# A change to a kernel

A Trainium2 kernel in Tile. Each change is traced through the code before it is run; then its result is given, and at the end why.

## The inputs

From the reference program:

~~~python
D_MODEL = 1024
BATCH = 1
SEQ = 256
DEPTH = 2
HEAD_DIM = 64
N_MIXERS = 2
DSW_GROUPS = ((128, 1), (512, 4), (2048, 16))
DSW_N_GROUPS = len(DSW_GROUPS)
DSW_HEADS_PER_GROUP = D_MODEL // (2 * HEAD_DIM)
DSW_HEADS = DSW_N_GROUPS * DSW_HEADS_PER_GROUP
DSW_OUT_WIDTH = DSW_HEADS_PER_GROUP * HEAD_DIM
MOBA_HEADS = D_MODEL // HEAD_DIM
MOBA_BLOCK = 256
MOBA_TOPK = 3
MOBA_Q_CHUNK = 32
D_FF = 4 * D_MODEL
REL_BUCKETS = 32
REL_MAX_DISTANCE = 2048
BIAS_HEADS = max(DSW_HEADS, MOBA_HEADS)
N_A_LAYERS = (DEPTH + 1) // 2
N_B_LAYERS = DEPTH // 2
EPS = 1e-6
NEG = -1e30
SCALE = HEAD_DIM ** -0.5
N_META = 16
N_Q_HEADS = 8
N_KV_HEADS = 2
GROUP = N_Q_HEADS // N_KV_HEADS
ATTN_WIDTH = N_Q_HEADS * HEAD_DIM
KV_WIDTH = N_KV_HEADS * HEAD_DIM
WINDOW = 128
BLOCK = 128
CONV_CH = D_MODEL // 2
CONV_WIDTH = 31
N_BUCKETS = 32
MAX_DISTANCE = 128
D_FF_2 = 2816
N_EXPERTS = 8
TOP_K = 2
D_EXPERT = 1408
N_DENSE = (DEPTH + 1) // 2
N_MOE = DEPTH // 2
ALPHA = (2 * DEPTH) ** 0.25
def setup_inputs(seed=0):
    out = dict(first_inputs(seed))
    for name, value in second_inputs(seed + 1).items():
        if name != "x":
            out[name + "_2"] = value
    return out
def setup_inputs(seed=0):
    import zlib
    import numpy as np
    out = dict(_drawn_inputs(seed))
    spreads = {}
    factors = {'norm_mix': 3.956,
     'a_q_gain': 8.0,
     'a_k_gain': 8.0,
     'b_q_gain': 8.0,
     'b_k_gain': 8.0,
     'conv_b_2': 4.421,
     'conv_ln_g_2': 6.049,
     'conv_ln_b_2': 8.0,
     'sinks_2': 8.0,
     'rel_bias_2': 2.677}
    for name, (base, spread) in spreads.items():
        noise = np.random.default_rng([zlib.crc32(name.encode()), seed]).standard_normal(out[name].shape)
        drawn = base * np.exp(spread * noise) if base else spread * noise
        out[name] = __import__('jax').numpy.asarray(drawn.astype(out[name].dtype))
    for name, factor in factors.items():
        out[name] = (out[name] * factor).astype(out[name].dtype)
    return out
~~~

## The kernel

This version passes the check below. Parts that the changes do not touch are left out, as marked.

~~~python
import math
from contextlib import ExitStack
import numpy as np
import concourse.bass as bass
import concourse.tile as tile
from concourse import mybir
from concourse._compat import with_exitstack
from concourse.masks import make_identity
import concourse._compat as _compat
def _warn_once_fixed(msg, *args, **kwargs):
    kwargs.pop("level", None)
    pass
# ... lines 13 to 19 left out
F = mybir.dt.float32
FR = mybir.dt.float32r
BF = mybir.dt.bfloat16
I32 = mybir.dt.int32
U32 = mybir.dt.uint32
AF = mybir.ActivationFunctionType
OP = mybir.AluOpType
AX = mybir.AxisListType
D = 1024
S = 256
M = 16
L = M + S
HD = 64
NEG = -1e30
ALPHA = 4 ** 0.25
KF = 0.703952253
KT = 4
# ... lines 37 to 48 stand in the diff
def _bucket(d, most):
    n = np.maximum(d, 0)
    nf = np.maximum(n, 1).astype(np.float32)
# ... lines 52 to 73 left out
class Metered:
    def __init__(self, engine, cost):
        self.engine, self.cost, self.time = engine, cost, 0.0
# ... lines 77 to 87 left out
def _vector_cost(name, a, k):
    ts = [t for t in list(a) + list(k.values()) if hasattr(t, "shape")]
    return max(0.2, (0.13 if name == "scalar_tensor_tensor" else 0.08) + max(map(_elements, ts)) / 960)
class Weights:
    def __init__(self, nc, vector, pool, parts):
        self.nc, self.vector, self.parts = nc, vector, parts
        self.rings = [(pool, RAWB, [])]
        self.plan, self.raw, self.hl = [], {}, {}
        self.loaded = self.split = self.piece = self.used = self.live = 0
    def add(self, w, rows, c0, cols, width=CW, whole=False):
        for c in range(c0, c0 + cols, width):
            cw = min(width, c0 + cols - c)
            kg = KT * CW // width
            for k in range(0, rows // 128, kg):
                self.plan.append((w, k, min(kg, rows // 128 - k), c, cw, whole))
# ... lines 103 to 111 left out
            t = pool.tile([128, KT * CW], F, name="raw", bufs=bufs)
# ... lines 113 to 124 left out
        _, _, kt, _, cw, whole = self.plan[i]
# ... lines 126 to 136 left out
        self.vector.tensor_tensor(lo, r, hi.bitcast(F), op=OP.subtract)
# ... lines 138 to 164 left out
def two_stacks_kernel(ctx: ExitStack, tc: tile.TileContext, tables,
# ... lines 166 to 172 left out
    consts = ctx.enter_context(tc.tile_pool(name="consts", bufs=1))
    state = ctx.enter_context(tc.tile_pool(name="state", bufs=1))
    raws = ctx.enter_context(tc.tile_pool(name="raws", bufs=RAWB))
    parts = ctx.enter_context(tc.tile_pool(name="parts", bufs=HB))
    work = ctx.enter_context(tc.tile_pool(name="work", bufs=2))
    psum = ctx.enter_context(tc.tile_pool(name="psum", bufs=1, space=bass.MemoryType.PSUM))
    dram = ctx.enter_context(tc.tile_pool(name="dram", bufs=1, space=bass.MemoryType.DRAM))
    ctx.enter_context(tc.manual_schedule())
    V, A, T, G = Metered(nc.vector, _vector_cost), nc.scalar, Metered(nc.tensor, _product_cost), nc.gpsimd
    W = Weights(nc, V, raws, parts)
# ... lines 183 to 185 left out
    win = [w_in[0], w_in[1]]
    wap, wcp, wout = [w_attn_proj[0], w_attn_proj[1]], [w_conv_proj[0], w_conv_proj[1]], [w_out[0], w_out[1]]
# ... lines 188 to 195 left out
    W.add(wo[0], 512, 0, D, D)
    W.add(w1[0], D, 0, 4096)
    W.add(w2[0], 4096, 0, D)
    for c in B_COLS:
        W.add(b_qkv, D, c, 512)
    W.add(wo[1], D, 0, D, D)
    W.add(w1[1], D, 0, 4096)
    W.add(w2[1], 4096, 0, D)
# ... lines 204 to 207 left out
                wt.add(mg[e], D, c, cw)
                wt.add(mu[e], D, c, cw)
            wt.add(md[e], 1408, 0, D)
# ... lines 211 to 218 stand in the diff
        if l == 0:
            for c in range(0, 2816, CW):
                cw = min(CW, 2816 - c)
                W.add(fg, D, c, cw)
                W.add(fu, D, c, cw)
            W.add(fd, 2816, 0, D)
        else:
            expert_plan(W)
    pend, bg, side, lanes = [], [], [], []
    clock, steps = [0], [2]
    weights = [W]
    marks, last = {}, [0.0]
    ahead, behind = [AHEAD], [BEHIND]
    def mark(*key):
        marks[key] = clock[0]
    def since(*key, lag=1):
        return key in marks and clock[0] - marks[key] >= lag
    def lane(units, ready, first, second, rate=lambda: 1):
        todo, held = list(units), []
# ... lines 238 to 246 left out
    def tick(n=1):
        clock[0] += 1
        for _ in range(steps[0]):
# ... lines 250 to 259 left out
        V.time = max(V.time, T.time - behind[0])
        still = T.time == last[0]
        for turn in range(4):
            before = V.time
# ... lines 264 to 270 left out
    def wait(f):
        while not f():
            tick()
    def later(f, n=1):
        pend.append((clock[0] + n, f))
# ... lines 276 to 278 left out
    def every(g):
        later(lambda: next(g, "end") == "end" or every(g))
    def flush():
        while pend:
            tick(0)
# ... lines 284 to 291 left out
    def wstat_rows(w, rows, X, ready, evac):
        nk = rows // 128
        acc = [psum.tile([128, 512], F, name="acc", bufs=4) for _ in range(4)]
        for k in range(0, nk, 2):
            kt, cw, ws = weights[0].get(w, k, 0)
            for j in range(kt):
                wait(lambda: ready(k + j))
# ... lines 299 to 309 left out
    def wstat(w, rows, c0, cols, X, n, evac, nt=1, fine=0):
# ... lines 311 to 319 left out
                            acc[m] = psum.tile([128, 512], F, name="acc", bufs=4)
# ... lines 321 to 330 left out
    def xstat(w, rows, c, X, toks, evac, nt=1):
        acc = {}
        nk = rows // 128
        for k in range(0, nk, KT):
            kt, cw, ws = weights[0].get(w, k, c)
            for tt in range(toks):
                if k == 0:
                    acc[tt] = psum.tile([128, 512], F, name="acc", bufs=4)
                o = acc[tt][:, :cw]
                ts = slice(tt * 128, tt * 128 + 128)
                for j in range(kt):
                    xh, xl = X(k + j)
                    hi, lo = ws[j]
                    T.matmul(o, lhsT=xh[:, ts], rhs=hi, start=(k + j == 0), stop=False)
                    T.matmul(o, lhsT=xh[:, ts], rhs=lo, start=False, stop=False)
                    T.matmul(o, lhsT=xl[:, ts], rhs=hi, start=False, stop=(k + j == nk - 1))
                    if toks == 1 and j == 1 and kt > 2:
                        tick(nt)
                if k + kt == nk:
                    evac(tt, o)
                if tt == toks - 1:
                    weights[0].done()
# ... lines 353 to 358 stand in the diff
    xin = p1.tile([128, 2, 1536], F, name="v")[:, :, :D]
    for t in range(2):
# ... lines 361 to 364 left out
    for i, gn in enumerate((a_q_gain, a_k_gain, b_q_gain, b_k_gain)):
        A.dma_start(pa[32 + i:33 + i].rearrange("o (s d) -> o s d", s=2),
                    bass.AP(tensor=gn.tensor, offset=gn.offset, ap=[[64, 1], [0, 2], [1, 64]]))
    W.load()
    rel1 = consts.tile([33, 24], F, name="rel1")
    G.dma_start(rel1[0:32], rel_bias)
    rel2 = consts.tile([33, 8], F, name="rel2")
# ... lines 372 to 374 left out
    iot = consts.tile([128, 128], F, name="iot")
    G.iota(iot, pattern=[[1, 128]], base=0, channel_multiplier=0, allow_small_or_imprecise_dtypes=True)
    before = consts.tile([128, 128], BF, name="before")
    G.memset(before, 1.0)
    G.affine_select(before, before, pattern=[[1, 128]], compare_op=OP.is_gt, fill=0.0, base=0, channel_multiplier=-1)
    ones = consts.tile([128, 128], BF, name="ones")
    G.memset(ones, 1.0)
    onesd = consts.tile([128, 128], F, name="onesd")
# ... lines 383 to 387 left out
        p = psum.tile([128, 512], F, name="st", bufs=3)
# ... lines 389 to 392 left out
            p = psum.tile([128, 512], F, name="st", bufs=3)
# ... lines 394 to 396 left out
    def bias_tables():
        for i, (r, h0, nh, o, n) in enumerate((
# ... lines 399 to 403 left out
            p = psum.tile([128, 512], F, name="st", bufs=3)
            T.matmul(p[:nh, :n], lhsT=r[:, h0:h0 + nh], rhs=hot[:33, :n], start=True, stop=True)
            t = p1.tile([128, 384], F, name="pT", bufs=5)
            A.activation(t[:nh, :n], p[:nh, :n], AF.Copy)
# ... lines 408 to 412 left out
    def skew(i, h0, nh, off, n, rows=128):
        a = scr[i][:]
        w = a.ap[0][0]
# ... lines 416 to 423 stand in the diff
            r0 = (0, 8, 16, 32, 48, 64)[i]
            v = a.rearrange("(k p) -> k p", p=128) if i < 2 else a.rearrange("l (k p) -> (l k) p", p=128)
# ... lines 426 to 431 left out
        G.dma_start(sinkb, bass.AP(tensor=sinks.tensor, offset=sinks.offset, ap=[[0, 128], [1, 16]]))
        rt = p1.tile([128, 384], F, name="pT", bufs=5)[:, :64]
        G.dma_start(rt.rearrange("p (k e) -> p k e", k=8), router[0].rearrange("(k p) e -> p k e", p=128))
        yield
        yield
        p = psum.tile([128, 512], F, name="st", bufs=3)
        T.transpose(p[:, :104], pb, ident[:104, :104])
        for l in range(2):
# ... lines 440 to 446 stand in the diff
            G.dma_start(mt[i], meta_tokens[:, 256 * i:256 * i + 256])
        yield
        yield
        p = psum.tile([128, 512], F, name="st", bufs=3)
        for k in range(8):
            T.transpose(p[:, k * M:k * M + M], mt[k // 2][:, k % 2 * 128:k % 2 * 128 + 128], ident[:M, :M])
        V.tensor_copy(h[:, :, 0:M], p[:, :8 * M].rearrange("p (k t) -> p k t", k=8))
        yield
    def temp(n):
        return work.tile([128, L], F, name="tmp", bufs=6)[:, :n]
    def split_into(hi, lo, src):
        A.activation(hi, src, AF.Copy)
        V.tensor_tensor(lo, src, hi.bitcast(F), op=OP.subtract)
    def rsqrt(xt, y, a):
        V.tensor_scalar(y.bitcast(I32), xt.bitcast(I32), -0.5, float(0x5f1ffff9), op0=OP.mult, op1=OP.add)
        s, c = -1.0, 2.38924456
        for i in range(3):
            V.tensor_tensor(a, y, y, op=OP.mult)
            V.scalar_tensor_tensor(a, a, s, xt, op0=OP.mult, op1=OP.mult)
            V.scalar_tensor_tensor(y, a, c, y, op0=OP.add, op1=OP.mult)
            s, c = -0.5 * KF * KF, 1.5
    def falling(a):
        d = [list(i) for i in a.ap]
        st, n = d[-1]
        return bass.AP(tensor=a.tensor, offset=a.offset + st * (n - 1), ap=d[:-1] + [[-st, n]])
# ... lines 472 to 478 left out
    def new_x():
        return (state.tile([128, 8, L + 2], FR, name="xhi"), state.tile([128, 8, L + 2], FR, name="xlo"))
    def sel_x(xt, a, b):
        return lambda k: (xt[0][:, k, a:b], xt[1][:, k, a:b])
    class Rms:
        def __init__(self, g0):
            self.g0 = g0
            self.x = new_x()
            self.sum = state.tile([128, L], F, name="sum2")[:, :S]
        def add(self, k):
            self.take(k)
            self.square(k)
# ... lines 491 to 504 left out
        def end(self):
            p = psum.tile([128, 512], F, name="st", bufs=3)
            T.matmul(p[:, :S], lhsT=onesd, rhs=self.sum, start=True, stop=True)
            self.ms = state.tile([128, L], F, name="sum1")[:, :S]
            V.tensor_scalar(self.ms, p[:, :S], 1e-6, None, op0=OP.add)
        def token_major(self):
            p = psum.tile([128, 512], F, name="st", bufs=3)
# ... lines 512 to 524 left out
            self.r2 = state.tile([128, L], F, name="mean")[:, :S]
            V.scalar_tensor_tensor(self.r2, y, KF * KF, y, op0=OP.mult, op1=OP.mult)
    class Norm:
        def __init__(self, beta, c0, g0, b0):
            self.beta, self.c0, self.n, self.g0, self.b0 = beta, c0, L - c0, g0, b0
            self.x = new_x()
            for j, p0 in ((L, g0), (L + 1, b0)):
                split_into(self.x[0][:, :, j], self.x[1][:, :, j], parb[:, p0:p0 + 8])
            self.s1 = state.tile([128, L], F, name="sum1")[:, :self.n]
            self.s2 = state.tile([128, L], F, name="sum2")[:, :self.n]
            self.ready = 0
        def col(self, p0, k):
            return parb[:, p0 + k:p0 + k + 1]
        def hk(self, k):
            return h[:, k, self.c0:]
# ... lines 540 to 557 left out
            p = psum.tile([128, 512], F, name="st", bufs=3)
# ... lines 559 to 568 left out
        def add(self, k):
            hk = self.hk(k)
            hi, lo = self.x[0][:, k, self.c0:L], self.x[1][:, k, self.c0:L]
            g = self.col(self.g0, k)
            A.activation(hi, hk, AF.Copy, scale=g)
            V.scalar_tensor_tensor(lo, hk, g, hi.bitcast(F), op0=OP.mult, op1=OP.subtract)
            if k == 0:
                A.activation(self.s2, hk, AF.Square)
            else:
                sq = temp(self.n)
                A.activation(sq, hk, AF.Square)
                V.tensor_tensor(self.s1, h[:, 0, self.c0:] if k == 1 else self.s1, hk, op=OP.add)
                V.tensor_tensor(self.s2, self.s2, sq, op=OP.add)
        def end(self):
            n = self.n
            p = psum.tile([128, 512], F, name="st", bufs=3)
            T.matmul(p[:, :n], lhsT=onesd, rhs=self.s1, start=True, stop=True)
            q = psum.tile([128, 512], F, name="st", bufs=3)
            T.matmul(q[:, :n], lhsT=onesd, rhs=self.s2, start=True, stop=True)
            self.mean = state.tile([128, L], F, name="mean")[:, :n]
            self.y = state.tile([128, L], F, name="rstd")[:, :n]
            msq = temp(n)
            A.activation(msq, p[:, :n], AF.Square)
            A.activation(self.mean, p[:, :n], AF.Copy)
            v = temp(n)
            V.scalar_tensor_tensor(v, q[:, :n], 1e-5, msq, op0=OP.add, op1=OP.subtract)
            rsqrt(v, self.y, temp(n))
            mark("norm")
        def fix(self, raw, n, o=None, p=128):
            t = temp(n)[:p]
            V.scalar_tensor_tensor(t, self.mean[:p], raw[:, n:n + 1], raw[:, :n], op0=OP.mult, op1=OP.subtract)
            o = t if o is None else o
            V.scalar_tensor_tensor(o, t, -KF, self.y[:p], op0=OP.mult, op1=OP.mult)
            return o, raw[:, n + 1:n + 2]
        def normalise(self, x2):
            g, b = [self.col(self.g0, k) for k in range(8)], [self.col(self.b0, k) for k in range(8)]
            for s in range(10):
                if s < 8:
                    hk = self.hk(s)
                    V.tensor_tensor(hk, hk, self.mean, op=OP.subtract)
                    V.scalar_tensor_tensor(hk, hk, KF, self.y, op0=OP.mult, op1=OP.mult)
                k = s - 1
                if 0 <= k < 8:
                    hk = self.hk(k)
                    if x2:
                        A.activation(x2[0][:, k, self.c0:], hk, AF.Identity, scale=g[k], bias=b[k])
                    A.activation(hk, hk, AF.Identity, scale=g[k], bias=b[k])
                k = s - 2
                if k >= 0 and x2:
# ... lines 618 to 623 stand in the diff
        if i < 3:
            G.dma_start(lgs[0][:, :, i, 0:128], skew(i, 0, 8, 128, 128))
# ... lines 626 to 629 left out
    def first_layer(l, rms, pool):
# ... lines 631 to 656 left out
        def qk(g, i, dst):
# ... lines 658 to 660 left out
            def evac(tt, acc):
                accs.append(acc)
                sq = pool.tile([128, 512], F, name="zn", bufs=3)
# ... lines 664 to 667 left out
            def norm():
# ... lines 669 to 677 left out
            def turn(tt, zn):
                p = psum.tile([128, 512], F, name="st", bufs=3)
                for b in range(4):
                    T.transpose(p[:, b * 128:b * 128 + 128], zn[:, b * 128:b * 128 + 128], ident)
                o = dst[:, :, tt * 128:tt * 128 + 128]
                A.activation(o if i else falling(o), p.rearrange("p (i t) -> p i t", i=4), AF.Copy,
                             scale=gs[:, i:i + 1])
                mark("qk", g, i, tt)
# ... lines 686 to 699 left out
            sp[u] = p = psum.tile([128, 512], F, name="st", bufs=3)
# ... lines 701 to 750 left out
        lanes.append(lane([(i, g) for i in range(nH) for g in range(nG)], lambda u: since("p", u[0]), turns, turned,
                          lambda: free() - len([1 for u in sp if u[0] != "t"])))
# ... lines 753 to 755 left out
        for g in range(3 if l == 0 else 2):
            if g == 2:
                wait(lambda: since("s", 7, 0, lag=0))
# ... lines 759 to 763 left out
        nrm = Rms(16 + 8 * l)
# ... lines 765 to 783 left out
        wstat(w1[l], D, 0, 4096, sel_x(nrm.x, M, L), S, relu2, fine=1)
# ... lines 785 to 808 left out
    nrm = first_layer(0, rms, p1)
    pool.close()
    with ExitStack() as ph:
        pool = ph.enter_context(tc.tile_pool(name="p2", bufs=1))
        rms = first_ffn(0, nrm, lambda: Rms(8), pool)
    with ExitStack() as ph:
        pool = ph.enter_context(tc.tile_pool(name="p3", bufs=1))
        nrm = first_layer(1, rms, pool)
    with ExitStack() as ph:
        pool = ph.enter_context(tc.tile_pool(name="p4", bufs=1))
        norm = first_ffn(1, nrm, lambda: EmbNorm(1.0, 0, 0, 8), pool)
    def second_layer(l, norm, pool):
        first = l == 0
        c0 = 0 if first else M
        n = L - c0
        gx = pool.tile([128, 4, L + 30], F, name="gx")
# ... lines 825 to 831 stand in the diff
        v = pool.tile([128, 3, 128], F, name="v2")
        Lg = pool.tile([128, 8, 418], F, name="Lg2")
        marks.clear()
        V.memset(gx[:, :, 0:30], 0.0)
# ... lines 836 to 842 left out
        if first:
# ... lines 844 to 852 left out
        def prepare():
# ... lines 854 to 857 left out
            for m in range(4):
                while not since("raw", 4 + m):
                    yield
                _, b = norm.fix(graw[:, m], L, gx[:, m, 30:])
# ... lines 862 to 867 left out
        def raw(dst, a=0):
            def f(m, acc):
                A.activation(dst[:, m, a:a + acc.shape[1]], acc, AF.Copy)
                mark("raw", m)
# ... lines 872 to 877 left out
        wait(lambda: since("h"))
# ... lines 879 to 899 left out
            p = psum.tile([128, 512], F, name="st", bufs=3)
# ... lines 901 to 907 left out
            p = psum.tile([128, 512], F, name="st", bufs=3)
# ... lines 909 to 927 left out
        Xq = lambda k: (h[:, k, c0:],)
# ... lines 929 to 946 left out
            p = psum.tile([128, 512], F, name="st", bufs=3)
# ... lines 948 to 962 left out
            sp[i] = p = psum.tile([128, 512], F, name="st", bufs=3)
# ... lines 964 to 1014 left out
        def meta():
            p = psum.tile([128, 512], F, name="st", bufs=3)
# ... lines 1017 to 1031 left out
            p = psum.tile([128, 512], F, name="st", bufs=3)
# ... lines 1033 to 1037 left out
            p = psum.tile([128, 512], F, name="st", bufs=3)
# ... lines 1039 to 1042 left out
            for s in range(2):
                V.tensor_copy(falling(O[64 * s:64 * s + 64, :, 0:M].rearrange("p (g m) t -> p g m t", g=2)),
                              pv_[:, :, s])
            yield
        bg.append(v_turn())
        if first:
            bg.append(meta())
        lanes.append(lane(range(8), lambda i: since("t", i) and not bg, pv, pv_out))
# ... lines 1051 to 1070 stand in the diff
        mark("sig")
        def ae(m, acc):
# ... lines 1073 to 1088 stand in the diff
        alo = pool.tile([128, 22, L], FR, name="alo")
        x2 = (pool.tile([128, 8, L], FR, name="x2h"), pool.tile([128, 8, L], FR, name="x2l"))
        marks.clear()
        graw = pool.tile([128, 2, 4, L + 2], F, name="graw")
        def prepare():
            while not since("norm", lag=NLAG):
                yield
            yield from norm.normalise(x2)
            mark("h")
            for m in range(4):
                while not since("raw", 1, m):
                    yield
                t, b = norm.fix(graw[:, 0, m], L)
                A.activation(t, t, AF.Silu, bias=b)
# ... lines 1103 to 1116 left out
        wait(lambda: since("h"))
        for c in range(CW, 2816, CW):
# ... lines 1119 to 1122 left out
            def ue(m, acc):
                t = temp(L)
                V.tensor_tensor(t, sg[:, m], acc, op=OP.mult)
                split_into(ahi[:, c // 128 + m], alo[:, c // 128 + m], t)
            wstat(fg, D, c, cw, X2, L, ge, fine=c == CW)
            wstat(fu, D, c, cw, X2, L, ue)
        wait(lambda: not bg)
        nrm = Norm(ALPHA, 0, 48, 64)
        wstat(fd, 2816, 0, D, lambda k: (ahi[:, k], alo[:, k]), L, nrm.evac)
        return nrm
    with ExitStack() as ph:
        pool = ph.enter_context(tc.tile_pool(name="p5", bufs=1))
        norm = second_layer(0, norm, pool)
# ... lines 1136 to 1235 stand in the diff
            for t in range(2):
                for i in range(2):
# ... lines 1238 to 1269 stand in the diff
            def ge(_, acc):
                su[0] = pool.tile([128, 512], F, name="su", bufs=2)[:, :acc.shape[1]]
                A.activation(su[0], acc, AF.Silu)
            def ue(c):
                def f(_, acc):
                    n = acc.shape[1]
                    a = pool.tile([128, 512], F, name="a", bufs=2)[:, :n]
                    V.tensor_tensor(a, su[0], acc, op=OP.mult)
                    def turn():
                        q = psum.tile([128, 512], F, name="acc", bufs=4)
                        for j in range(n // 128):
                            T.transpose(q[:, 128 * j:128 * j + 128], a[:, 128 * j:128 * j + 128], ident)
                        j0 = c // 128
                        split_into(aTh[:, j0:j0 + n // 128], aTl[:, j0:j0 + n // 128],
                                   q[:, :n].rearrange("p (j s) -> p j s", s=128))
                    later(turn, 2)
                return f
# ... lines 1287 to 1302 stand in the diff
            for c in (0, 512):
                xstat(md[e], 1408, c, lambda k: (aTh[:, k], aTl[:, k]), 1, de(c))
        for _ in gather(0):
# ... lines 1306 to 1320 stand in the diff
    with tc.If(most > 128):
        again = Weights(nc, V, raws, parts)
        expert_plan(again)
# ... lines 1324 to 1329 stand in the diff
        for j in range(2):
            V.bn_stats(bs[:, t, j], yt[:, t, 512 * j:512 * j + 512])
# ... lines 1332 to 1335 left out
    rsqrt(v1, r1, pool.tile([128, 2], F, name="a1"))
    V.tensor_scalar(r1, r1, KF, None, op0=OP.mult)
    for t in range(2):
        for j in range(2):
            o = yt[:, t, 512 * j:512 * j + 512]
            V.tensor_scalar(o, o, mv[:, t, 0:1], r1[:, t:t + 1], op0=OP.subtract, op1=OP.mult)
            V.tensor_tensor(o, o, grow[:, 512 * j:512 * j + 512], op=OP.mult)
            V.tensor_tensor(o, o, brow[:, 512 * j:512 * j + 512], op=OP.add)
# ... lines 1344 to 1350 left out
def kernel(**inputs):
# ... lines 1352 to 1357 left out
    for name, a in [("tables", distance_tables())] + [(n, np.ascontiguousarray(inputs[n])) for n in _INS]:
        arrays[f"in_{name}_dram"] = a
        args.append(nc.dram_tensor(f"in_{name}_dram", a.shape, _mybir.dt.from_np(a.dtype), kind="ExternalInput").ap())
    for i, (shape, dtype) in enumerate(_OUTS):
        dt = _mybir.dt.from_np(np.dtype(dtype))
        args.append(nc.dram_tensor(f"out_{i}_dram", shape, dt, kind="ExternalOutput").ap())
# ... lines 1364 to 1367 left out
~~~

## The check

Each version is built for the chip and then run in the instruction-level simulator with its race detector on. The run must end, and the outputs must be finite and agree with the reference within bounds. A version can fail by a data race, a semaphore race, a deadlock, NaN or inf, wrong values, a read of memory that it has not written, or a refusal by the build. The simulator fills memory that was never written with NaN and refuses most reads of bytes that still belong to an earlier tile. Tile gives a tile its slot at its first write; tiles of one tag take their slots in the order in which the code first writes them, while other ready work may be reordered; a deadlock over slots is found when the kernel is built. The race detector takes semaphore waits and drains, with what follows from them, as order. Queue order serves between TensorE's matmuls and transposes, except in the row-tile case below; on another engine it does not order a compute instruction's write after an earlier compute instruction's read, whatever the distance. It also counts as data races, when nothing orders them, two engines on one PSUM bank and 32-partition quadrant, reads included; two matmuls from different row tiles of one tiling mode into one bank and quadrant; and two Pool instructions in which different Q7 cores both read or both write the same 16 partitions, the cores being counted from each operand's start partition. A wait on an engine's compute instruction covers its earlier compute instructions. Most reads of SBUF or PSUM bytes last written under another tensor's name are refused, padding included.

## Change 1, to the kernel above

~~~diff
--- before.py
+++ after.py
@@ -37,12 +37,12 @@
 CW = 512
 PT = 2
 RAWB = 4
+RAWB2 = 2
 HB = 6
 VL = 383
 RATE = 2
 NLAG = 4
 AHEAD = -1.0
-GW = 2048
 MIX = (-1, 2)
 BEHIND = 2.0
 CT = 3
@@ -211,8 +211,7 @@
     for l in range(2):
         W.add(win[l], D, 768, 1024)
         W.add(win[l], D, 0, 768, whole=True)
-        W.add(win[l], D, 1792, GW, whole=True)
-        W.add(win[l], D, 1792 + GW, 2048 - GW)
+        W.add(win[l], D, 1792, 2048, whole=True)
         W.add(wap[l], 512, 0, D, whole=True)
         W.add(wcp[l], 512, 0, D, whole=True)
         W.add(wout[l], D, 0, D)
@@ -353,6 +352,8 @@
                 tick(nt)
     ident = consts.tile([128, 128], F, name="ident")
     make_identity(nc, ident)
+    identr = consts.tile([128, 128], FR, name="identr")
+    nc.vector.tensor_copy(identr, ident)
     h = state.tile([128, 8, L], F, name="h")
     pool = ctx.enter_context(ExitStack())
     p1 = pool.enter_context(tc.tile_pool(name="p1", bufs=1))
@@ -416,8 +417,8 @@
         return bass.AP(tensor=a.tensor, offset=a.offset + h0 * w + off, ap=[[1, rows], [w, nh], [1, n]])
     parb = consts.tile([128, 104 + 248], F, name="parb")
     sinkb = consts.tile([128, 16], F, name="sinkb")
-    rth = consts.tile([128, 64], FR, name="rth")
-    rtl = consts.tile([128, 64], FR, name="rtl")
+    rg = consts.tile([128, 8, 9], F, name="rg")
+    rsum = consts.tile([128, 2, 8], F, name="rsum")
     def late_params():
         pb = p1.tile([128, 384], F, name="pT", bufs=5)[:104, :128]
         for i, (a, n) in enumerate(((emb_ln_g, 8), (emb_ln_b, 8), (ln1_g, 16), (ln1_b, 16), (ln2_g, 16), (ln2_b, 16))):
@@ -440,7 +441,16 @@
             T.transpose(p[:, 104 + 124 * l:228 + 124 * l], dwr[:, l], ident[:124, :124])
         V.tensor_copy(parb, p[:, :352])
         yield
-        split_into(rth, rtl, rt)
+        rt = rt.rearrange("p (k e) -> p k e", k=8)
+        V.memset(rg[:, :, 8:9], 1.0 / D)
+        V.tensor_tensor(rg[:, :, 0:8], rt, parb[:, 24:32, None].to_broadcast([128, 8, 8]), op=OP.mult)
+        V.tensor_tensor(rt, rt, parb[:, 40:48, None].to_broadcast([128, 8, 8]), op=OP.mult)
+        V.tensor_reduce(rsum[:, 0], rg[:, :, 0:8].rearrange("p k e -> p e k"), AX.X, OP.add)
+        V.tensor_reduce(rsum[:, 1], rt.rearrange("p k e -> p e k"), AX.X, OP.add)
+        yield
+        p = psum.tile([128, 512], F, name="st", bufs=3)
+        T.matmul(p[:, :16], lhsT=onesd, rhs=rsum, start=True, stop=True)
+        V.tensor_scalar(rsum, p[:, :16].rearrange("p (t e) -> p t e", t=2), float(D), None, op0=OP.mult)
         yield
         mt = [p1.tile([128, 384], F, name="pT", bufs=5)[:M, :256] for _ in range(4)]
         for i in range(4):
@@ -618,6 +628,30 @@
                     V.tensor_tensor(x2[1][:, k, self.c0:], self.hk(k), x2[0][:, k, self.c0:].bitcast(F),
                                     op=OP.subtract)
                 yield
+    class LastNorm(Norm):
+        def __init__(self, beta, c0, g0, b0):
+            self.beta, self.c0, self.n, self.g0, self.b0 = beta, c0, L - c0, g0, b0
+            self.ready = 0
+            self.sums = psum.tile([128, 512], F, name="o", bufs=1)
+            self.turned = {}
+        def add(self, k):
+            sq = temp(S)
+            A.activation(sq, self.hk(k), AF.Square)
+            later(lambda: self.turn(k, sq), 1 + k // 4)
+        def turn(self, k, sq):
+            j = k // 4
+            for t in range(2):
+                if (j, t) not in self.turned:
+                    nm, bufs = ("acc", 4) if j else ("st", 3)
+                    self.turned[j, t] = psum.tile([128, 512], F, name=nm, bufs=bufs)
+                ts = slice(128 * t, 128 * t + 128)
+                hk = self.hk(k)[:, ts]
+                c = 16 * t
+                T.matmul(self.sums[:, c:c + 9], lhsT=hk, rhs=rg[:, k], start=(k + t == 0), stop=(k == 7),
+                         skip_group_check=True)
+                T.matmul(self.sums[:, c + 9:c + 10], lhsT=sq[:, ts], rhs=onesd[:, 0:1], start=False, stop=(k == 7),
+                         skip_group_check=True)
+                T.transpose(self.turned[j, t][:, k % 4 * 128:k % 4 * 128 + 128], hk, ident)
     lgs = {}
     def fill_bias(i):
         mark("bias", i)
@@ -825,7 +859,7 @@
         cv = pool.tile([128, 4, L], F, name="cv")
         graw = pool.tile([128, 8, L + 2], F, name="graw")
         sga = pool.tile([128, 8, L], F, name="sga")
-        sgc = pool.tile([128, 8, L], F, name="sgc")
+        sgc = graw
         qT = pool.tile([128, 4, L], F, name="qT")
         kT = pool.tile([128, 2, 274], F, name="kT")
         vT = pool.tile([128, L], F, name="vT")
@@ -1051,20 +1085,11 @@
         lanes.append(lane(range(8), lambda i: since("p", i) and not bg, turns, turned))
         lanes.append(lane(range(8), lambda i: since("s", i), exps, shares))
         lanes.append(lane(range(8), lambda i: True, score, biased))
-        xd = new_x()
-        def divide():
-            for k in range(8):
-                split_into(xd[0][:, k, c0:L], xd[1][:, k, c0:L], h[:, k, c0:])
-                yield
-            mark("xd")
-        if GW < 2048:
-            bg.append(divide())
         def gates(m, acc):
             raw(*((sga, c0) if m < 8 else (sgc, c0)))(m % 8, acc)
-        wstat(win[l], D, 1792, GW, Xq, n, gates)
-        if GW < 2048:
-            wait(lambda: since("xd", lag=0))
-            wstat(win[l], D, 1792 + GW, 2048 - GW, sel_x(xd, c0, L), n, lambda m, acc: gates(m + GW // 128, acc))
+        wstat(win[l], D, 1792, 1024, Xq, n, gates)
+        wait(lambda: since("gx", 3, lag=0))
+        wstat(win[l], D, 2816, 1024, Xq, n, lambda m, acc: gates(m + 8, acc))
         wait(lambda: not (bg or lanes))
         for t in (sga, sgc):
             A.activation(t[:, :, c0:L], t[:, :, c0:L], AF.Sigmoid)
@@ -1073,16 +1098,16 @@
             V.tensor_tensor(sga[:, m, c0:L], acc, sga[:, m, c0:L], op=OP.mult)
         wstat(wap[l], 512, 0, D, lambda k: (O[:, k, c0:],), n, ae, fine=1)
         wait(lambda: since("cu", lag=0))
-        xm = (pool.tile([128, 8, L], FR, name="xmh"), pool.tile([128, 8, L], FR, name="xml"))
+        xm = new_x() if not first else (pool.tile([128, 8, L], FR, name="xmh"), pool.tile([128, 8, L], FR, name="xml"))
         def ce(m, acc):
             u = temp(n)
-            V.tensor_tensor(u, acc, sgc[:, m, c0:], op=OP.mult)
+            V.tensor_tensor(u, acc, sgc[:, m, c0:L], op=OP.mult)
             V.tensor_tensor(u, u, sga[:, m, c0:L], op=OP.add)
-            split_into(xm[0][:, m, c0:], xm[1][:, m, c0:], u)
+            split_into(xm[0][:, m, c0:L], xm[1][:, m, c0:L], u)
         wstat(wcp[l], 512, 0, D, lambda k: (cv[:, k, c0:],), n, ce)
         ahead[0], behind[0] = AHEAD, BEHIND
-        nrm = Norm(ALPHA, c0, 16 + 8 * l, 32 + 8 * l)
-        wstat(wout[l], D, 0, D, lambda k: (xm[0][:, k, c0:], xm[1][:, k, c0:]), n, nrm.evac, fine=1)
+        nrm = (Norm if first else LastNorm)(ALPHA, c0, 16 + 8 * l, 32 + 8 * l)
+        wstat(wout[l], D, 0, D, lambda k: (xm[0][:, k, c0:L], xm[1][:, k, c0:L]), n, nrm.evac, fine=1)
         return nrm
     def second_ffn(norm, pool):
         ahi = pool.tile([128, 22, L], FR, name="ahi")
@@ -1136,100 +1161,119 @@
     with ExitStack() as ph:
         pool = ph.enter_context(tc.tile_pool(name="p6", bufs=1))
         norm = second_ffn(norm, pool)
+    keep = ctx.enter_context(tc.tile_pool(name="p7", bufs=1))
+    yt = keep.tile([128, 2, D], F, name="yt")
+    sel = keep.tile([128, 2, 8], F, name="sel")
+    comb = keep.tile([128, 2, 8], F, name="comb")
+    rk = keep.tile([128, 2, 8], F, name="rk")
+    cnt = keep.tile([128, 1], I32, name="cnt")
+    def rows_of(pool, a, b):
+        r = []
+        for n, v in (("grow", a), ("brow", b)):
+            r.append(pool.tile([128, D], F, name=n))
+            A.dma_start(r[-1], bass.AP(tensor=v.tensor, offset=v.offset + D, ap=[[0, 128], [1, D]]))
+        return r
     with ExitStack() as ph:
-        pool = ph.enter_context(tc.tile_pool(name="p7", bufs=1))
+        pool = ph.enter_context(tc.tile_pool(name="p8", bufs=1))
+        grow, brow = rows_of(pool, ln1_g, ln1_b)
         norm = second_layer(1, norm, pool)
-    pool = ctx.enter_context(tc.tile_pool(name="p8", bufs=1))
-    yt = pool.tile([128, 2, D], F, name="yt")
-    grow = pool.tile([128, D], F, name="grow")
-    brow = pool.tile([128, D], F, name="brow")
-    for t, a in ((grow, ln2_g), (brow, ln2_b)):
-        A.dma_start(t, bass.AP(tensor=a.tensor, offset=a.offset + D, ap=[[0, 128], [1, D]]))
-    p = psum.tile([128, 512], F, name="acc", bufs=4)
-    for k in range(8):
-        xh, xl = norm.x[0][:, k, M:], norm.x[1][:, k, M:]
-        ks = slice(8 * k, 8 * k + 8)
-        T.matmul(p[:8, :S + 2], lhsT=rth[:, ks], rhs=xh, start=(k == 0), stop=False)
-        T.matmul(p[:8, :S + 2], lhsT=rth[:, ks], rhs=xl, start=False, stop=False)
-        T.matmul(p[:8, :S + 2], lhsT=rtl[:, ks], rhs=xh, start=False, stop=(k == 7))
-    tick()
-    tick()
-    norm.end()
-    sel = pool.tile([128, 2, 8], F, name="sel")
-    comb = pool.tile([128, 2, 8], F, name="comb")
-    rk = pool.tile([128, 2, 8], F, name="rk")
-    cnt = pool.tile([128, 1], I32, name="cnt")
-    def route():
-        lraw = pool.tile([8, S + 2], F, name="lraw")
-        V.tensor_copy(lraw, p[:8, :S + 2])
-        t, b = norm.fix(lraw, S, p=8)
-        V.tensor_scalar(t, t, b, None, op0=OP.add)
-        yield
-        q = psum.tile([128, 512], F, name="st", bufs=3)
-        for i in range(2):
-            T.transpose(q[:, 8 * i:8 * i + 8], t[:, 128 * i:128 * i + 128], ident[:8, :8])
-        lg = pool.tile([128, 2, 8], F, name="lg")
-        V.tensor_copy(lg, q[:, :16].rearrange("p (t e) -> p t e", t=2))
-        yield
-        m8 = pool.tile([128, 2, 8], F, name="m8")
-        i8 = pool.tile([128, 2, 8], U32, name="i8")
-        for i in range(2):
-            V.max(m8[:, i], lg[:, i])
-        yield
-        for i in range(2):
-            V.max_index(i8[:, i], m8[:, i], lg[:, i])
-        gt = pool.tile([128, 2, 4], F, name="gt")
-        V.tensor_tensor(gt[:, :, 0], m8[:, :, 1], m8[:, :, 0], op=OP.subtract)
-        A.activation(gt[:, :, 1], gt[:, :, 0], AF.Exp)
-        yield
-        f8 = pool.tile([128, 2, 2], F, name="f8")
-        V.tensor_copy(f8, i8[:, :, 0:2])
-        V.tensor_scalar(gt[:, :, 0], gt[:, :, 1], 1.0, None, op0=OP.add)
-        yield
-        s2 = pool.tile([128, 2, 2, 8], F, name="s2")
-        for i in range(2):
-            for j in range(2):
-                V.tensor_scalar(s2[:, i, j], iot[:, 0:8], f8[:, i, j:j + 1], None, op0=OP.is_equal)
-        V.tensor_tensor(sel, s2[:, :, 0], s2[:, :, 1], op=OP.add)
-        sb = pool.tile([128, 2, 8], BF, name="sb")
-        V.tensor_copy(sb, sel)
-        yield
-        q = psum.tile([128, 512], F, name="st", bufs=3)
-        T.matmul(q[:, 0:8], lhsT=before, rhs=sb[:, 0], start=True, stop=True)
-        T.matmul(q[:, 8:16], lhsT=ones, rhs=sb[:, 0], start=True, stop=False)
-        T.matmul(q[:, 8:16], lhsT=before, rhs=sb[:, 1], start=False, stop=True)
-        T.matmul(q[:, 16:24], lhsT=ones, rhs=sb[:, 0], start=True, stop=False)
-        T.matmul(q[:, 16:24], lhsT=ones, rhs=sb[:, 1], start=False, stop=True)
-        V.tensor_copy(rk, q[:, :16].rearrange("p (t e) -> p t e", t=2))
-        yield
-        V.reciprocal(gt[:, :, 2], gt[:, :, 0])
-        V.tensor_tensor(gt[:, :, 3], gt[:, :, 1], gt[:, :, 2], op=OP.mult)
-        for i in range(2):
-            V.tensor_scalar(comb[:, i], s2[:, i, 0], gt[:, i, 2:3], None, op0=OP.mult)
-            V.scalar_tensor_tensor(comb[:, i], s2[:, i, 1], gt[:, i, 3:4], comb[:, i], op0=OP.mult, op1=OP.add)
-        mc = pool.tile([128, 1], F, name="mc")
-        V.tensor_reduce(mc, q[:, 16:24], AX.X, OP.max)
-        V.tensor_copy(cnt, mc)
-        yield
-    nm = norm.normalise(None)
-    for _ in route():
-        next(nm, 0)
-    for _ in nm:
-        pass
-    th = new_x()
-    hth, htl = (t.rearrange("p a b -> p (a b)")[:, :2 * D].rearrange("p (t d) -> p t d", t=2) for t in th)
-    for j in range(2):
-        for t in range(2):
-            q = psum.tile([128, 512], F, name="acc", bufs=4)
-            for k in range(4):
-                T.transpose(q[:, 128 * k:128 * k + 128], h[:, 4 * j + k, M + 128 * t:M + 128 * t + 128], ident)
-            c = slice(512 * j, 512 * j + 512)
-            split_into(hth[:, t, c], htl[:, t, c], q)
-            A.activation(yt[:, t, c], q, AF.Copy, scale=ALPHA)
+        steps[0] = 0
+        flush()
+        st = pool.tile([128, 2, 10], F, name="stt")
+        V.tensor_copy(st, norm.sums[:, :32].rearrange("p (t c) -> p t c", c=16)[:, :, 0:10])
+        mean = st[:, :, 8]
+        tv, ty, tr, tn = (pool.tile([128, 2], F, name=f"tok{i}") for i in range(4))
+        V.tensor_tensor(tv, mean, mean, op=OP.mult)
+        V.scalar_tensor_tensor(tv, st[:, :, 9], 1e-5, tv, op0=OP.add, op1=OP.subtract)
+        rsqrt(tv, ty, tn)
+        V.tensor_scalar(tr, ty, KF, None, op0=OP.mult)
+        V.scalar_tensor_tensor(tn, mean, -1.0, tr, op0=OP.mult, op1=OP.mult)
+        th = new_x()
+        hth, htl = (t.rearrange("p a b -> p (a b)")[:, :2 * D].rearrange("p (t d) -> p t d", t=2) for t in th)
+        zs = {}
+        for jt in ((0, 0), (0, 1), (1, 0), (1, 1)):
+            zs[jt] = pool.tile([128, 512], F, name="zs", bufs=4)
+            t = jt[1]
+            A.activation(zs[jt], norm.turned[jt], AF.Identity, scale=tr[:, t:t + 1], bias=tn[:, t:t + 1])
+        def whole():
+            js = list(zs)
+            def scaled(j, t):
+                V.tensor_tensor(zs[j, t], zs[j, t], grow[:, 512 * j:512 * j + 512], op=OP.mult)
+            def moved(j, t):
+                c = slice(512 * j, 512 * j + 512)
+                V.tensor_tensor(zs[j, t], zs[j, t], brow[:, c], op=OP.add)
+                A.activation(hth[:, t, c], zs[j, t], AF.Copy)
+            def rest(j, t):
+                c = slice(512 * j, 512 * j + 512)
+                V.tensor_tensor(htl[:, t, c], zs[j, t], hth[:, t, c].bitcast(F), op=OP.subtract)
+                A.activation(yt[:, t, c], zs[j, t], AF.Copy, scale=ALPHA)
+            for s in range(6):
+                for f, o in ((scaled, 0), (rest, 2), (moved, 1)):
+                    if 0 <= s - o < 4:
+                        f(*js[s - o])
+                        yield
+        def route():
+            lg = pool.tile([128, 2, 8], F, name="lg")
+            mc = pool.tile([128, 2, 8], F, name="mcs")
+            for t in range(2):
+                V.scalar_tensor_tensor(mc[:, t], rsum[:, 0], mean[:, t:t + 1], st[:, t, 0:8], op0=OP.mult,
+                                       op1=OP.subtract)
+            V.tensor_scalar(tv, tr, -1.0, None, op0=OP.mult)
+            for t in range(2):
+                V.scalar_tensor_tensor(lg[:, t], mc[:, t], tv[:, t:t + 1], rsum[:, 1], op0=OP.mult, op1=OP.add)
+            yield
+            m8 = pool.tile([128, 2, 8], F, name="m8")
+            i8 = pool.tile([128, 2, 8], U32, name="i8")
+            for i in range(2):
+                V.max(m8[:, i], lg[:, i])
+            for i in range(2):
+                V.max_index(i8[:, i], m8[:, i], lg[:, i])
+            gt = pool.tile([128, 2, 4], F, name="gt")
+            V.tensor_tensor(gt[:, :, 0], m8[:, :, 1], m8[:, :, 0], op=OP.subtract)
+            A.activation(gt[:, :, 1], gt[:, :, 0], AF.Exp)
+            f8 = pool.tile([128, 2, 2], F, name="f8")
+            V.tensor_copy(f8, i8[:, :, 0:2])
+            yield
+            s2 = pool.tile([128, 2, 2, 8], F, name="s2")
+            for i in range(2):
+                for j in range(2):
+                    V.tensor_scalar(s2[:, i, j], iot[:, 0:8], f8[:, i, j:j + 1], None, op0=OP.is_equal)
+            V.tensor_tensor(sel, s2[:, :, 0], s2[:, :, 1], op=OP.add)
+            sb = pool.tile([128, 2, 8], BF, name="sb")
+            V.tensor_copy(sb, sel)
+            q = psum.tile([128, 512], F, name="st", bufs=3)
+            T.matmul(q[:, 0:8], lhsT=before, rhs=sb[:, 0], start=True, stop=True)
+            T.matmul(q[:, 8:16], lhsT=ones, rhs=sb[:, 0], start=True, stop=False)
+            T.matmul(q[:, 8:16], lhsT=before, rhs=sb[:, 1], start=False, stop=True)
+            T.matmul(q[:, 16:24], lhsT=ones, rhs=sb[:, 0], start=True, stop=False)
+            T.matmul(q[:, 16:24], lhsT=ones, rhs=sb[:, 1], start=False, stop=True)
+            yield
+            V.tensor_copy(rk, q[:, :16].rearrange("p (t e) -> p t e", t=2))
+            mc = pool.tile([128, 1], F, name="mc")
+            V.tensor_reduce(mc, q[:, 16:24], AX.X, OP.max)
+            V.tensor_copy(cnt, mc)
+            yield
+            V.tensor_scalar(gt[:, :, 0], gt[:, :, 1], 1.0, None, op0=OP.add)
+            V.reciprocal(gt[:, :, 2], gt[:, :, 0])
+            V.tensor_tensor(gt[:, :, 3], gt[:, :, 1], gt[:, :, 2], op=OP.mult)
+            for i in range(2):
+                V.tensor_scalar(comb[:, i], s2[:, i, 0], gt[:, i, 2:3], None, op0=OP.mult)
+                V.scalar_tensor_tensor(comb[:, i], s2[:, i, 1], gt[:, i, 3:4], comb[:, i], op0=OP.mult, op1=OP.add)
+            yield
+        nm = whole()
+        for _ in route():
+            next(nm, 0)
+            W.step()
+        for _ in nm:
+            W.step()
+        steps[0] = 2
+    oht = state.tile([128, 8, L], FR, name="h")[:, 0:4, 0:S].rearrange("p e (t s) -> p e t s", t=2)
     def experts(pool, base):
         if base:
             V.tensor_scalar(rk, rk, -float(base), None, op0=OP.add)
-        oht = pool.tile([128, 8, 2, 128], F, name="oht")
+        cb = [pool.tile([128, 2, 8], FR, name=f"cb{i}") for i in range(2)]
+        split_into(cb[0], cb[1], comb)
+        gsl = pool.tile([128, 8], F, name="gsl")
         xg, oh, ya = {}, {}, {}
         def gather(e):
             oh[e] = pool.tile([128, 2, 2, 128], FR, name="oh")
@@ -1238,32 +1282,30 @@
                     V.tensor_scalar(oh[e][:, t, i], iot, rk[:, t, e + i:e + i + 1], sel[:, t, e + i:e + i + 1],
                                     op0=OP.is_equal, op1=OP.mult)
             yield
-            xg[e] = (pool.tile([128, 8, 2, 128], FR, name="xgh", bufs=2),
-                     pool.tile([128, 8, 2, 128], FR, name="xgl", bufs=2))
+            xg[e] = pool.tile([128, 8, 2, 2, 128], FR, name="xg", bufs=2)
             for k in range(8):
                 q = psum.tile([128, 512], F, name="acc", bufs=4)
                 for i, src in enumerate((hth, htl)):
                     for t in range(2):
                         T.matmul(q[:, 256 * i:256 * i + 256], lhsT=src[:, t, 128 * k:128 * k + 128], rhs=oh[e][:, t],
                                  start=(t == 0), stop=(t == 1))
-                A.activation(xg[e][0][:, k], q[:, 0:256].rearrange("p (i s) -> p i s", i=2), AF.Copy)
-                V.tensor_copy(xg[e][1][:, k], q[:, 256:512].rearrange("p (i s) -> p i s", i=2))
+                A.activation(xg[e][:, k], q.rearrange("p (x i s) -> p x i s", x=2, i=2), AF.Copy)
                 if k % 2:
                     yield
             for i in range(2):
-                ohg = pool.tile([128, 2, 128], F, name="ohg", bufs=2)
-                for t in range(2):
-                    V.tensor_scalar(ohg[:, t], iot, rk[:, t, e + i:e + i + 1], comb[:, t, e + i:e + i + 1],
-                                    op0=OP.is_equal, op1=OP.mult)
-                yield
                 q = psum.tile([128, 512], F, name="acc", bufs=4)
                 for t in range(2):
-                    T.transpose(q[:, 128 * t:128 * t + 128], ohg[:, t], ident)
-                A.activation(oht[:, e + i], q[:, :256].rearrange("p (t s) -> p t s", t=2), AF.Copy)
+                    T.matmul(q[:, 128 * t:128 * t + 128], lhsT=oh[e][:, t, i], rhs=identr, start=True, stop=True)
+                for t in range(2):
+                    for x in range(2):
+                        T.matmul(q[:, 256:264], lhsT=oh[e][:, t, i], rhs=cb[x][:, t], start=(t + x == 0),
+                                 stop=(t + x == 2))
+                A.activation(oht[:, (e + i) % 4], q[:, :256].rearrange("p (t s) -> p t s", t=2), AF.Copy)
+                A.activation(gsl[:, e + i:e + i + 1], q[:, 256 + e + i:257 + e + i], AF.Copy)
                 yield
         def expert(e):
             i = e % 2
-            X = lambda k: tuple(t[:, k, i] for t in xg[e - i])
+            X = lambda k: (xg[e - i][:, k, 0, i], xg[e - i][:, k, 1, i])
             aTh = pool.tile([128, 11, 128], FR, name="aTh")
             aTl = pool.tile([128, 11, 128], FR, name="aTl")
             su = {}
@@ -1287,16 +1329,21 @@
             for c in range(0, 1408, CW):
                 xstat(mg[e], D, c, X, 1, ge)
                 xstat(mu[e], D, c, X, 1, ue(c))
-            ys = pool.tile([128, D], F, name="ys", bufs=1)
             def de(c):
                 def f(_, acc):
-                    A.activation(ys[:, c:c + 512], acc, AF.Copy)
+                    yh = pool.tile([128, 512], FR, name="yh", bufs=2)
+                    yl = pool.tile([128, 512], FR, name="yl", bufs=2)
+                    g = gsl[:, e:e + 1]
+                    A.activation(yh, acc, AF.Copy, scale=g)
+                    V.scalar_tensor_tensor(yl, acc, g, yh.bitcast(F), op0=OP.mult, op1=OP.subtract)
                     def scatter():
                         for t in range(2):
                             if e == 0:
                                 nm = "o" if (t, c) == (1, 512) else "st"
                                 ya[t, c] = psum.tile([128, 512], F, name=nm, bufs=1 if nm == "o" else 3)
-                            T.matmul(ya[t, c], lhsT=oht[:, e, t], rhs=ys[:, c:c + 512], start=(e == 0), stop=(e == 7),
+                            T.matmul(ya[t, c], lhsT=oht[:, e % 4, t], rhs=yh, start=(e == 0), stop=False,
+                                     skip_group_check=True)
+                            T.matmul(ya[t, c], lhsT=oht[:, e % 4, t], rhs=yl, start=False, stop=(e == 7),
                                      skip_group_check=True)
                     later(scatter, 2)
                 return f
@@ -1306,15 +1353,13 @@
             pass
         for e in range(8):
             if e % 2 == 0 and e < 6:
-                bg.append(gather(e + 2))
+                every(gather(e + 2))
             expert(e)
-            if e % 2:
-                while bg:
-                    tick()
         flush()
         for c in (0, 512):
             for t in range(2):
                 V.tensor_tensor(yt[:, t, c:c + 512], yt[:, t, c:c + 512], ya[t, c], op=OP.add)
+    W.rings.append((ctx.enter_context(tc.tile_pool(name="raws2", bufs=RAWB2)), RAWB2, []))
     with ExitStack() as ph:
         experts(ph.enter_context(tc.tile_pool(name="p9", bufs=1)), 0)
     most = nc.values_load(cnt[0:1, 0:1], min_val=0, max_val=S)
@@ -1324,6 +1369,8 @@
         weights[0] = again
         with ExitStack() as ph:
             experts(ph.enter_context(tc.tile_pool(name="p10", bufs=1)), 128)
+    pool = ctx.enter_context(tc.tile_pool(name="p11", bufs=1))
+    grow, brow = rows_of(pool, ln2_g, ln2_b)
     bs = pool.tile([128, 2, 2, 6], F, name="bs")
     mv = pool.tile([128, 2, 2], F, name="mv")
     for t in range(2):
~~~

### Trace

1. Inventory, in diff order.
- Constants: `RAWB2 = 2` added, `GW` removed.
- Plan: `win` columns 1792..3839 become one `whole` entry run.
- Consts: `identr` added; `rth`/`rtl` become `rg` [128,8,9] and `rsum` [128,2,8], filled in `late_params`.
- `LastNorm`: PSUM tags "o", "st", "acc".
- `sgc = graw`; `xd` removed; the gate product is cut in two around `since("gx", 3)`; for l=1 `xm` moves to `new_x()`.
- Pools `keep` (p7), p8 for layer 1, p11 at the end; token-major normalisation and routing are rewritten.
- `oht` moves to the state tag "h", with four expert slots; `xg` merges two tiles; `gsl`, `cb`, `yh`, `yl` are new; gather runs by `every`; ring raws2 added.

2. Plan against use. The old GW was 2048, so the second add was empty. The new run gives c = 1792, 2304, 2816, 3328. `wstat(win[l], D, 1792, 1024, ...)` takes the first two and `2816, 1024` the last two, with `m + 8` restoring the index. They agree. The `xd` code was dead: its `split_into` ran only if `GW < 2048`, so no live wait goes with it.

3. Router constants. `parb` holds emb g 0:8, emb b 8:16, ln1_g 16:32, ln1_b 32:48, so 24:32 and 40:48 are layer 1's gain and bias. `rsum` is reduced over k, multiplied by `onesd` and by D. `onesd` must be 1/D, since `Norm.end` adds 1e-5 directly to its product; 1/1024 is exact. The matmul writes 16 columns and reads 16. `rt` has its last read before the four `mt` tiles of tag "pT" are written.

4. Do the `sums` groups survive sharing a bank? k=0, t=0: columns 0:9 with start=True clear the bits of the whole bank. Column 9 has start=False, bit clear, so it overwrites. t=1: `k + t == 0` is false, so columns 16:26 overwrite clear bits. k=1..7 only add. The Trainium skill's PSUM page allows exactly this idiom on disjoint columns. `st` copies only columns 0:10 and 16:26, all written.

5. Can the PSUM slots deadlock? `turned[0,t]` takes two of three "st" slots. `turned[1,t]` needs two "acc" slots while m=4..7 hold four. `1 + k // 4` delays turn(4) by two ticks; if a fine `wstat` ticks once per output, m=4 and m=5 have both been evacuated by then. The granularity is in lines 311 to 330, left out; the delay fits that reading. The routing `q` takes the third "st" slot. `sq` waits at most about two ticks among six "tmp" slots.

6. Unseen base methods. `LastNorm` has no `x`, `s1` or `s2`. `Norm.evac` is left out; `add`, which used them, is overridden. `ready` and `beta` are set. Nothing printed reads `x` from this norm afterwards.

7. Is `graw` still needed when the gates overwrite it? `norm.fix(graw[:, m], ...)` is in `prepare`, and the second gate product waits for `("gx", 3)`. Tile orders a write after earlier-traced reads. The mark itself sits in lines left out. The `L + 2` columns are handled: all reads of `sgc` are `c0:` to `L`, written by the gates under the same tile.

8. `xm = new_x()` at l=1 takes xhi/xlo when the previous norm's x has had its last read; the projections using it are traced earlier. Then `th = new_x()` follows the wout reads. 8*274 = 2192 covers the 2048 used, and all 2048 are written by `moved` and `rest`.

9. Normalisation algebra. `tv` = E[x²]+1e-5−mean²; `tr` = KF·y, as `fix` uses it; `tn` = −mean·tr. Identity gives (x−mean)r. Logits: (mean·R − s)(−r) + B = r(s − mean·R) + B, correct. In `whole`, s=0 scales tile 0, s=1 scales 1 and moves 0, s=2 scales 2, finishes 0, moves 1; s=5 finishes tile 3. All four pass through each stage in order. `grow`/`brow` there come from ln1 at offset D, the right row.

10. `oht` lifetime. The state tag "h" has one slot. h's last reads are the `turn` matmuls and transposes, emitted by `flush()`; the new tile is first written in gather(0). S=256 splits into t=2, s=128, and only written parts are read.

11. Gather without its old drain. A gather needs about eight ticks. An expert gives 2 ticks for each of six products over D, plus 3 for each of two over 1408: 18. Two experts give 36, so gather(e+2) is done before expert(e+2). `xg` has two slots: xg[4] replaces xg[0], last read in expert 1, already traced. `oh` has one slot, and the former gather is complete.

12. Does the modulo-4 table overwrite a live entry? gather(4) runs in expert 2 and writes slots 0 and 1 at its sixth and seventh steps. Expert 1's last scatter, from `later(scatter, 2)`, reads slot 1 and is emitted within two ticks. gather(6) against expert 3's slot 3 is the same. Safe.

13. The gather product: oh.T @ identr is [slot, token], the lhsT that scatter needs. Columns 256:264 start once at t+x=0, with the earlier 256 columns complete; t+x==2 only on the last stops. Selecting column 256+e+i gives that expert's weight per slot. `yh + yl` equals acc·g. `scalar_tensor_tensor` has one PSUM tensor, and its second tensor, `yh`, is SBUF. ACT and DVE read the same bank, but DVE waits for `yh`, written by that ACT read. `ya` starts only on the e=0 `yh` matmul, so yl and later experts add; "st" has three and "o" one, and no other st tile is written meanwhile.

14. Space. Layer 1: removed 8704 (sgc) + 17408 (xm); added 8192 yt, 8192 rows, 8192 zs and small tiles, about 24.6 KB+, so it does not grow materially. Experts phase: removed oht 8192, ohg 2048, ys 4096, rows 8192 and roughly 1.5 KB of routing tiles; added yh/yl 8192, raws2 16384, small ones. Net near 1 KB with the consts. The total cannot be formed from the printed lines.

15. Names: `W.step()` and the use of `rings` sit in lines left out; `rings` was already a list of triples of this shape. In the If block `again` has its own ring, and `experts` re-splits `comb`.

16. Weighing. No fault follows from a printed line. The riskiest access is the reduced `oht`, closed by the two-tick scatter against gather's sixth step; next is `turned[1,t]` on "acc", supported by the delay of two. The remaining risk is small SBUF growth and hidden `evac`, `wstat` and ring code. The forecast is a pass.

Verdict before the run: it passes the check (chance of passing: 79 in 100).

### Result

The version passed the check.

## Why change 1 passed

A near version deadlocked:

~~~text
DeadlockException: Deadlock detected!
Tile acc_12425 (needed by I-12428, InstMatmult from kernel.py::81) is waiting for a slot of tag 'acc' (without tag= or offset=, a tile's tag is its name) of pool 'psum' (bufs=4); all of that tag's slots are held by acc_12317, acc_12341, acc_12365, acc_12421.
Tile raw_12500 (needed by I-12501, InstDMACopy from kernel.py::115) is waiting for a slot of tag 'raw' (without tag= or offset=, a tile's tag is its name) of pool 'raws' (bufs=4); all of that tag's slots are held by raw_12173, raw_12236, raw_12298, raw_12386.
If the tiles on a line above must be live at the same time, raise bufs= for their tag or give some of them another tag.
[cut]
~~~

From that version to this one (the hunks that bear on the fault; 7 others are left out):

~~~diff
--- before.py
+++ after.py
@@ -638,5 +638,5 @@
             sq = temp(S)
             A.activation(sq, self.hk(k), AF.Square)
-            later(lambda: self.turn(k, sq))
+            later(lambda: self.turn(k, sq), 1 + k // 4)
         def turn(self, k, sq):
             j = k // 4
~~~

The tightest place is `turned[1, t]`, which needs two "acc" slots, while the last output group of the `wout` product holds all four until its outputs are evacuated.

`later(lambda: self.turn(k, sq), 1 + k // 4)` delays `turn` by two ticks for k = 4..7. By then outputs 4 and 5 have apparently both been evacuated, so two slots are free; the ticks inside `wstat` are left out.

The near version waited one tick. Its message fits `turn(4)` exactly, though the assignment of ids is likely, not stated. Each t issues a tile, two matmuls into `sums` and a transpose, so acc_12421 is `turned[1, 0]`. acc_12425 is `turned[1, 1]`, and I-12428 is its transpose. acc_12317, acc_12341 and acc_12365, evenly 24 apart, are outputs 5, 6 and 7. Three accumulators plus one turned tile fill `bufs=4`. The matmuls that would finish output 5 stand behind the blocked transpose on TensorE. The raw_12500 line is likely the knock-on: weight buffers wait for the same stalled products.

The slot count comes from the message and the tile calls; the order of first writes comes from the check's rules. The seven hunks left out are described above as not bearing on the fault; they are not printed.

On a chip. No chip run of this version is shown, and a pass in the simulator leaves that open.

The trace in hindsight. Step 5 decided it: it named two "acc" slots wanted while four were held, and the two-tick delay. It inferred the ticks of `wstat` from left-out lines, and the pair of runs supports that reading.

Step 11 is false: "2 ticks for each of six products over D, plus 3 for each of two over 1408: 18". `xstat` ticks at `j == 1` and again by the `tick(nt)` printed at the head of the `ident` hunk. That gives 4 per D product and 6 per 1408 product, so 24 + 12 = 36 per expert and 72 for two, not "36". Its conclusion only gains margin.

Steps 6, 7 and 15 leaned on left-out `evac`, mark and ring code. The pass settles those in the simulator, and step 14's space.

To carry over. Under `tc.manual_schedule()`, when a deferred callback takes slots from a tag that a running product also holds, count at the callback's tick how many accumulators are already evacuated, and require as many free slots as the callback holds at once.
